# A change to a kernel

A Trainium2 kernel in raw Bass. Each change is traced through the code before it is run; then its result is given, and at the end why.

## The inputs

From the reference program:

~~~python
D_MODEL = 1024
BATCH = 1
SEQ = 256
DEPTH = 1
D_MIX = D_MODEL
D_POOL = D_MIX // 2
D_ATTN = D_MIX - D_POOL
POOL_WINDOWS = (2, 4, 8, 16)
N_POOL_GROUPS = len(POOL_WINDOWS)
POOL_GROUP_DIM = D_POOL // N_POOL_GROUPS
HEAD_DIM = 64
N_HEADS = D_ATTN // HEAD_DIM
DILATION_PAIRS = ((128, 1), (512, 4), (2048, 16))
Q_BLOCK = 128
D_PROJ_IN = D_POOL + 3 * D_ATTN
D_FF = 2816
N_MOD = 9
EPS = 1e-6
DEPTH_2 = 2
N_MIXERS = 2
N_HEADS_2 = D_MODEL // HEAD_DIM
MIX_WIDTH = N_HEADS_2 * HEAD_DIM
N_KV_A = max(1, N_HEADS_2 // 8)
N_KV_B = max(1, N_HEADS_2 // 4)
WINDOW = 128
MOBA_BLOCK = 256
MOBA_TOPK = 3
MOBA_Q_CHUNK = 16
ROPE_THETA = 10000.0
NORM_EPS = 1e-5
NEG = -1e30
N_LAYERS_A = (DEPTH_2 + 1) // 2
N_LAYERS_B = DEPTH_2 // 2
IN_A = 2 * MIX_WIDTH + 2 * N_KV_A * HEAD_DIM
IN_B = 2 * MIX_WIDTH + 2 * N_KV_B * HEAD_DIM
_drawn_inputs = setup_inputs
def setup_inputs(seed=0):
    out = dict(first_inputs(seed))
    for name, value in second_inputs(seed + 1).items():
        if name != "x":
            out[name + "_2"] = value
    return out
def setup_inputs(seed=0):
    import zlib
    import numpy as np
    out = dict(_drawn_inputs(seed))
    spreads = {}
    factors = {'b_ada': 2.69,
     'g_ffn1': 7.367,
     'g_mix': 4.872,
     'pool_scale': 5.284,
     'g_ffn2': 7.279,
     'norm_g_2': 8.0,
     'sinks_a_2': 5.317,
     'final_g_2': 2.943}
    for name, (base, spread) in spreads.items():
        noise = np.random.default_rng([zlib.crc32(name.encode()), seed]).standard_normal(out[name].shape)
        drawn = base * np.exp(spread * noise) if base else spread * noise
        out[name] = jnp.asarray(drawn.astype(out[name].dtype))
    for name, factor in factors.items():
        out[name] = (out[name] * factor).astype(out[name].dtype)
    return out
~~~

## The kernel

This version passes the check below. Parts that the changes do not touch are left out, as marked.

~~~python
from contextlib import ExitStack
import numpy as np
import concourse.bass as bass
from concourse import mybir
F32 = mybir.dt.float32
F32R = mybir.dt.float32r
ALU = mybir.AluOpType
ACT = mybir.ActivationFunctionType
AX_X = mybir.AxisListType.X
P = 128
S = 256
D = 1024
# ... lines 13 to 17 left out
NS = 3
# ... lines 19 to 48 left out
        w = 2 ** (g + 1)
        out[:, C_COUNT + 16 * g:C_COUNT + 16 * (g + 1)] = w / np.minimum(np.arange(16) + 1, w)
    return out
MIX_NORM = {"pool": 1, "window": 4, "causal": 5}
STAT = {4: 3, 5: 4}
def mixer_plan():
    u, p, r, h, g, y, z = 3 * FB, 0, 0, 0, 0, 0, 0
    mods = 20
    plans = {}
    for name in ("pool", "window", "causal"):
        steps = []
# ... lines 60 to 86 stand in the diff
                    y += 1
                else:
# ... lines 89 to 95 stand in the diff
                h += 4
            elif kind == "MOD":
                st["h"] = h
            elif kind == "TPV":
# ... lines 100 to 109 stand in the diff
            steps.append(st)
        for st, after in zip(steps, steps[1:]):
            st["next"] = after
        if name == "pool":
            u += 3 * FB
        plans[name] = steps
    assert u == 3 * FB + 12 + 3 * FB + 13 + 14
    return plans, u
PLANS, UNITS = mixer_plan()
BY_ROWS = range(19, 32)
ADA_SLOT = {a: 1 if 9 <= a < 19 else a % 2 for a in range(MOD_START, MOD_UNITS)}
ADA_SLOT.update({a: (0, 2, 1)[(a - 19) % 3] for a in BY_ROWS})
# ... lines 122 to 132 left out
RESIDUAL = {1: 0, 2: 1, 3: 2, 5: 3}
def build(nc, x, c, w_ada, b_ada, g_ffn1, w1_gate, w1_up, w1_down, g_mix, w_in, w_pool, pool_scale, w_out,
          g_ffn2, w2_gate, w2_up, w2_down, g_final, norm_g_2, w_in_a_2, sinks_a_2, w_in_b_2, w_out_2,
          final_g_2, shape_consts, out):
    with ExitStack() as ctx:
        def sb(name, shape, dt=F32):
            return ctx.enter_context(nc.sbuf_tensor(name, shape, dt))
        def sem(name):
            return ctx.enter_context(nc.semaphore(name))
        raw = sb("raw", [P, NS, UNIT])
        whi = sb("whi", [P, NS, UNIT], F32R)
        wlo = sb("wlo", [P, NS, UNIT], F32R)
# ... lines 145 to 158 left out
        kraw = sb("kraw", [P, 2, S])
        kd = sb("kd", [P, 4, S])
# ... lines 161 to 183 left out
        rcol = sb("rcol", [P, 2])
# ... lines 185 to 191 left out
        acc = [ctx.enter_context(nc.psum_tensor(f"acc{i}", [P, 512], F32)) for i in range(4)]
# ... lines 193 to 225 left out
        landed = [sem(f"landed{s}") for s in range(NS)]
        hi_done = sem("hi_done")
        lo_done = sem("lo_done")
# ... lines 229 to 259 left out
        plain_sums = sem("plain_sums")
        plain_mm = sem("plain_mm")
        plain_std = sem("plain_std")
        t_done = sem("t_done")
        nhi_done = sem("nhi_done")
        nlo_done = sem("nlo_done")
        silu_done = sem("silu_done")
        hid_done = sem("hid_done")
        hhi_done = sem("hhi_done")
        hlo_done = sem("hlo_done")
# ... lines 270 to 275 stand in the diff
        kd_done = sem("kd_done")
        pooled = sem("pooled")
        alibi_done = sem("alibi_done")
        sc_done = sem("sc_done")
        sm_read = sem("sm_read")
        nm_done = sem("nm_done")
        ex_done = sem("ex_done")
        p_done = sem("p_done")
        tp_done = sem("tp_done")
        pt_done = sem("pt_done")
# ... lines 286 to 308 left out
        in_w = {"pool": by_chunk(w_in[0]), "window": by_chunk(w_in_a_2[0]), "causal": by_chunk(w_in_b_2[0])}
        out_w = {"pool": by_chunk(w_out[0]), "window": by_chunk(w_out_2[0]), "causal": by_chunk(w_out_2[1])}
        first_col = {"pool": dict(U=0, Q=512, K=1024, V=1536), "window": dict(Q=0, KV=1024, Z=1280),
                     "causal": dict(Q=0, K=1024, V=1280, Z=1536)}
# ... lines 313 to 319 left out
        def head_place(mixer, local):
            kv = {"pool": local // 2, "window": local // 8, "causal": local // 4}[mixer]
            v = {"pool": local, "window": local // 8, "causal": local // 4}[mixer]
            return local % 2, kv, HD * v
        @block.sync
        def _(sp):
            def load_unit(u, view, add=0, reps=None):
                if u >= NS or reps is not None:
                    sp.wait_ge(lo_done, u - NS + 1 + (3 * reps if reps is not None else 0))
                sp.dma_start(raw[:, u % NS, :].rearrange("p (c n) -> p c n", c=view.shape[1]),
                             view).then_inc(landed[u % NS], 16)
# ... lines 331 to 353 left out
            for f in range(2):
# ... lines 355 to 361 left out
                first = f == 0
                if first:
# ... lines 364 to 370 left out
                for start, end in ((1, 4), (4, FB - 1)) if first else ((0, 4), (4, FB - 1)):
                    with sp.Fori(start, end) as j:
# ... lines 373 to 376 left out
                        if first:
                            load_ada(10, reps=j - 1)
                    if end == 4 and first:
                        sp.dma_start(consts[:, P:C_END], shape_consts[:, P:C_END]).then_inc(tables_in, 16)
                        load_ada(19)
                        load_ada(20)
                    elif end == 4:
                        load_ada(34)
                        load_ada(35)
                load_unit(base + 32, down[:, 2 * (FB - 1):2 * FB, :])
                if first:
                    sp.dma_start(wpool[:, :, :], w_pool[0].rearrange("g c d -> c g d")).then_inc(wpool_in, 16)
                    ada_after = {3 * FB: (21,), 3 * FB + 2: (22,), 3 * FB + 3: (23,), 3 * FB + 4: (24,), 3 * FB + 5: (25,),
                                 3 * FB + 6: (26,), 3 * FB + 7: (27,), 3 * FB + 8: (28,), 3 * FB + 9: (29,),
# ... lines 391 to 397 stand in the diff
                            load_unit(st["u"], out_w[name][:, :, n * UC:(n + 1) * UC])
                        else:
                            at = first_col[name][st["kind"]] + n * UC
                            load_unit(st["u"], in_w[name][:, :, at:at + UC])
                        for a in ada_after.get(st["u"], ()):
                            load_ada(a)
                if first:
                    sp.dma_start(fgain[:, :], final_g_2.rearrange("(a n) -> a n", a=1).to_broadcast([P, D])
                                 ).then_inc(late_in, 16)
                    sp.dma_start(sinks[:, :], sinks_a_2.to_broadcast([P, 16])).then_inc(late_in, 16)
# ... lines 408 to 413 left out
        def _(pool):
# ... lines 415 to 423 left out
            def add_squares(k):
                for m in range(1, 4):
# ... lines 426 to 428 left out
                    first = sq[:, 0] if m == 1 else std[:, :]
                    nc.gpsimd.tensor_tensor(std[:, :], first, sq[:, m], ALU.add).then_inc(sqs_done, 1)
# ... lines 431 to 466 left out
            for st in PLANS["pool"]:
                if st["kind"] == "U":
                    pool.wait_ge(job_out, st["p"] + 1)
                    pooling(2 * st["i"])
                    pooling(2 * st["i"] + 1)
                elif st["kind"] == "SC":
# ... lines 473 to 486 left out
        def _(act):
            def high(u, reps=None, by=None):
                if u >= UNITS:
                    return
                n = 16 * (u // NS + 1)
                act.wait_ge(landed[u % NS], n + 16 * reps if reps is not None else n)
                nc.scalar.activation(whi[:, u % NS], raw[:, u % NS], ACT.Copy).then_inc(hi_done, 1)
# ... lines 494 to 510 left out
            def input_high(k, chunks=range(DC)):
                for m in chunks:
                    act.wait_ge(res_done, DC * (3 if k == 4 else 5) + m + 1)
                    nc.scalar.activation(nhi[:, m], hT[:, m], ACT.Copy, scale=input_gain(k, m)).then_inc(nhi_done, 1)
# ... lines 515 to 526 left out
            def job(st):
                kind, i, mixer = st["kind"], st["i"], st["mixer"]
                if kind == "Z":
# ... lines 530 to 532 left out
                bank = acc[st["p"] % 2]
                pair = bank[:, :].rearrange("p (b n) -> p b n", b=2)
                if kind == "U":
                    ins = nc.scalar.activation(tmp[:, 2 * i:2 * i + 2, 8:8 + S], pair, ACT.Copy)
                elif kind == "K":
                    to = kd[:, 2 * i:2 * i + 2] if mixer == "pool" else kraw[:, :, :]
                    ins = nc.scalar.activation(to, pair, ACT.Copy)
                elif kind == "V" and mixer == "pool":
                    ins = nc.scalar.activation(vv[:, :, UC * i:UC * (i + 1)], pair, ACT.Copy)
                elif kind == "V":
                    act.wait_ge(rcol_done, 2)
                    for b in range(2):
# ... lines 545 to 551 stand in the diff
                    for b in range(2):
                        ins = nc.scalar.activation(vv[:, b, 0:P], bank[:, S + b * P:S + (b + 1) * P], ACT.Copy,
                                                   scale=rcol[:, b:b + 1])
                elif kind == "Q":
                    ins = nc.scalar.activation(qT[:, :, :] if mixer == "pool" else qraw[:, :, :], pair, ACT.Copy,
                                               scale=SCALE)
                elif kind == "Z":
                    if i:
                        act.wait_ge(og_done, z_pairs[mixer] + 2 * i)
                    ins = nc.scalar.activation(sz[:, :, :], pair, ACT.Tanh, scale=0.5)
                else:
                    if i:
                        act.wait_ge(ylo_done, st["y"])
                    for n in range(2):
                        ch = 48 + 2 * i + n
                        ins = nc.scalar.activation(kraw[:, n], pair[:, n], ACT.Copy, scale=gainT[:, ch:ch + 1])
                ins.then_inc(job_out, 1)
                if kind == "Z" or (kind == "Q" and st["next"]["kind"] == "TPV") or (kind == "V" and st["next"]["kind"] == "SC"):
                    return
                if kind == "W":
                    act.wait_ge(job_out, st["p"] + 1)
                    nc.scalar.activation(yhi[:, 2 * i:2 * i + 2], kraw[:, :, :], ACT.Copy).then_inc(yhi_done, 1)
                elif kind != "KV":
                    high(st["u"] + NS)
                if kind == "K" and mixer == "causal":
                    deviation(STAT[5])
                    load_exp()
            def duplicate(st):
                act.wait_ge(rope_done, st["r"] + 1)
                for half in range(2):
                    for src in range(2):
                        if st["mixer"] == "window":
                            to, of = kd[64 * half:64 * half + 64, src], kraw[64 * src:64 * src + 64, 0]
                        else:
                            to, of = kd[64 * half:64 * half + 64, src::2], kraw[64 * src:64 * src + 64, :]
                        ins = nc.scalar.activation(to, of, ACT.Copy)
                ins.then_inc(kd_done, 1)
                if st["mixer"] == "window":
                    act.wait_ge(plain_mm, 1)
                    nc.scalar.activation(std[:, :], ss_ps, ACT.Sqrt, bias=tiny[:, 0:1], scale=1.0 / D).then_inc(plain_std, 1)
                    load_exp()
            def softmax(st, heads=range(4)):
                for n in heads:
# ... lines 595 to 597 left out
                    if st["mixer"] == "window":
# ... lines 599 to 604 left out
            def probabilities(st, n):
                h = st["h"] + n
                act.wait_ge(tp_done, h + 1)
                nc.scalar.activation(probT[:, h % 2], tp[h % 2][:, 0:SW], ACT.Copy).then_inc(pt_done, 1)
            def outputs(st, early):
                if not early:
# ... lines 611 to 614 left out
                for n in range(2):
                    g = st["g"] + n
                    act.wait_ge(og_done, g + 1)
                    nc.scalar.activation(yhi[:, y_chunk(st, n)], og[:, g % 2], ACT.Copy).then_inc(yhi_done, 1)
            def mixer(name):
                before = None
                for st in PLANS[name]:
                    if st["kind"] == "Q" and st["next"]["kind"] == "TPV":
                        probabilities(st["next"], 0)
                        probabilities(st["next"], 1)
                        if before["kind"] == "SC" and name != "pool":
                            high(before["after"] + NS)
                    if st["kind"] == "Z" or st["kind"] == "V" and st["next"]["kind"] == "SC":
# ... lines 628 to 635 stand in the diff
                            job(before)
                            softmax(st, (2, 3))
                            st["after"] = before["u"]
                            if before["kind"] == "V" or st["next"]["kind"] != "Q":
                                high(before["u"] + NS)
                        else:
                            softmax(st)
                            high(st["late"] + NS)
                    elif st["kind"] == "TPV":
                        early = before["kind"] == "Q"
                        outputs(st, early)
                        if early and name == "pool":
                            st["next"]["late"] = before["u"]
                        elif early:
                            high(before["u"] + NS)
                    elif st["kind"] in ("OUTB", "OUT"):
                        j = st["i"]
                        if name == "causal":
                            act.wait_ge(fin_mm, j + 1)
                        else:
                            k = MIX_NORM[name] + 1
                            act.wait_ge(delta, DC * RESIDUAL[k] + 2 * j + 2)
# ... lines 658 to 663 left out
                        if j < 3 or name == "causal":
                            high(st["u"] + NS)
                    before = st
            def ffn(f):
# ... lines 668 to 675 left out
                def hidden_high(i, reps=None, buf=0):
                    act.wait_ge(hid_done, n0 + i + 1 + (reps if reps is not None else 0))
                    nc.scalar.activation(hid_hi[buf][:, :, :], hidden, ACT.Copy).then_inc(hhi_done, 1)
# ... lines 679 to 741 left out
            mixer("window")
            high(PLANS["causal"][0]["u"] + 2)
            mixer("causal")
# ... lines 745 to 755 left out
        def _(dve):
# ... lines 757 to 761 left out
            def low(u, reps=None):
                if u >= UNITS:
                    return
                dve.wait_ge(hi_done, u + 1 + (3 * reps if reps is not None else 0))
                nc.vector.tensor_tensor(wlo[:, u % NS], raw[:, u % NS], whi[:, u % NS].bitcast(F32),
                                        ALU.subtract).then_inc(lo_done, 1)
            def residual(k, chunks=range(DC)):
                for m in chunks:
                    dve.wait_ge(delta, DC * RESIDUAL[k] + 2 * (m // 2) + 2)
                    bank = acc[m // 2] if k in (1, 3) else out_acc[RESIDUAL[k]][m // 2]
                    upd = bank[:, (m % 2) * S:(m % 2 + 1) * S]
# ... lines 773 to 811 left out
            def token_column(k):
                dve.wait_ge(rcol_sum, k - 3)
                nc.vector.tensor_copy(rcol[:, :], rcol_ps).then_inc(rcol_done, 1)
            def plain_inverse():
                dve.wait_ge(plain_std, 1)
                link(nc.vector.reciprocal(rstd3, std[:, :]))
            def first_output(chunks):
                for m in chunks:
                    nc.vector.scalar_tensor_tensor(out=hT[:, m], in0=hT[:, m], scalar=gainT[:, gain_col[3] + m:gain_col[3] + m + 1],
                                                   in1=rstd3, op0=ALU.mult, op1=ALU.mult).then_inc(res_done, 1)
# ... lines 822 to 863 left out
                    nc.vector.scalar_tensor_tensor(out=tn[:, m % 4], in0=hT[:, m], scalar=norm_gain(0, m),
                                                   in1=rstd[:, :], op0=ALU.mult, op1=ALU.mult).then_inc(t_done, 1)
                for m in (2 * i, 2 * i + 1):
                    dve.wait_ge(nhi_done, m + 1)
                    nc.vector.scalar_tensor_tensor(out=nlo[:, m], in0=tn[:, m % 4], scalar=norm_shift(0, m),
                                                   in1=nhi[:, m].bitcast(F32), op0=ALU.add,
                                                   op1=ALU.subtract).then_inc(nlo_done, 1)
            def job(st):
                if st["kind"] == "W":
                    dve.wait_ge(yhi_done, st["y"] + 1)
# ... lines 874 to 886 stand in the diff
                    src, ps = kraw[:, 0], rot_ps[:, 0:S]
                    a, b, to, co, si = rope_c[:, 0], rope_s[:, 0], kraw[:, 0], cos_r, sin_r
                else:
                    src = kraw[:, :, :] if st["kind"] == "ROTK" else qraw[:, :, :]
                    ps = rot_ps[:, :].rearrange("p (b n) -> p b n", b=2)
                    a, b, co, si = rope_c, rope_s, cos2, sin2
                    to = kraw[:, :, :] if st["kind"] == "ROTK" else qT[:, :, :]
                nc.vector.tensor_tensor(a, src, co, ALU.mult).then_inc(dve_step, 1)
                dve.wait_ge(rot_done, st["r"] + 1)
                steps[0] += 1
                link(nc.vector.tensor_tensor(b, ps, si, ALU.mult))
                nc.vector.tensor_tensor(to, a, b, ALU.add).then_inc(rope_done, 1)
            def masked_max(st, n):
# ... lines 900 to 905 left out
                else:
                    at = C_WIN if st["mixer"] == "window" else C_CAUSAL
# ... lines 908 to 914 left out
                if st["mixer"] == "window":
# ... lines 916 to 920 left out
            def divide(st, n):
# ... lines 922 to 924 left out
                if st["mixer"] == "window":
# ... lines 926 to 940 left out
                        ins = nc.vector.scalar_tensor_tensor(out=og[:, g % 2], in0=o, scalar=0.5, in1=sz[:, n],
                                                             op0=ALU.mult, op1=ALU.mult)
                    ins.then_inc(og_done, 1)
                    ch = y_chunk(st, n)
                    dve.wait_ge(yhi_done, st["y"] + n + 1)
                    nc.vector.tensor_tensor(ylo[:, ch], og[:, g % 2], yhi[:, ch].bitcast(F32),
                                            ALU.subtract).then_inc(ylo_done, 1)
            def mixer(name):
                before, query = None, None
                for st in PLANS[name]:
# ... lines 951 to 969 stand in the diff
                                scale_z(before)
                            divide(st, 1)
                            masked_max(st, 2)
                            if before["kind"] == "Z":
                                gate(before)
                        else:
                            divide(st, 0)
                            masked_max(st, 2)
                            divide(st, 1)
# ... lines 979 to 991 stand in the diff
                            residual(MIX_NORM[name] + 1, range(2 * st["i"], 2 * st["i"] + 2))
                        if name == "window":
                            input_low(5, 2 * st["i"])
                            input_low(5, 2 * st["i"] + 1)
                        if st["i"] < 3 or name == "causal":
                            low(st["u"] + NS)
                    elif kind == "ROW":
                        copy_late_row(st["i"])
                    elif kind == "MOD":
                        mod_out(st["i"], mod2_ps if st["i"] == 30 else mod3_ps)
                    before = st
# ... lines 1003 to 1006 left out
            def gate(st):
                dve.wait_ge(job_out, st["p"] + 1)
                pair = acc[st["p"] % 2][:, :].rearrange("p (b n) -> p b n", b=2)
                nc.vector.scalar_tensor_tensor(out=sz[:, :, :], in0=sz[:, :, :], scalar=1.0, in1=pair, op0=ALU.add,
                                               op1=ALU.mult).then_inc(z_done, 1)
            def ffn(f):
# ... lines 1013 to 1025 left out
                low(base + 3)
                dve.wait_ge(ffn_used, done + 2)
                hidden_product(0)
                low(base + 4)
# ... lines 1030 to 1033 left out
                for start, end in ((0, FB - 2),) if f == 0 else ((0, 2), (2, 6), (6, FB - 2)):
                    with dve.Fori(start, end) as j:
                        u = base + 2
                        low(u + 3, reps=j)
                        dve.wait_ge(ffn_used, 3 * j + (done + 4))
                        hidden_product(1, reps=j)
                        low(u + 4, reps=j)
                        hidden_low(1, reps=j)
                        low(u + 5, reps=j)
# ... lines 1043 to 1052 left out
                low(u + 3)
# ... lines 1054 to 1056 left out
                low(u + 4)
                if f == 0:
                    low(u + 5)
# ... lines 1060 to 1069 left out
                else:
# ... lines 1071 to 1075 left out
                    low(u + 5)
# ... lines 1077 to 1094 left out
            for i in range(4):
                if i:
                    copy_row(2 * i)
                if i == 3:
                    low(0)
# ... lines 1100 to 1102 left out
            low(1)
            low(2)
            ffn(0)
            normalise(1)
            low(FFN_UNIT[0] + 3 * FB + 2)
# ... lines 1108 to 1112 left out
            low(FFN_UNIT[1] + 2)
            ffn(1)
            low(FFN_UNIT[1] + 3 * FB + 2)
            dve.wait_ge(late_in, 32)
            dve.wait_ge(cols_done, 1)
            mixer("window")
            low(PLANS["causal"][0]["u"] + 2)
            mixer("causal")
# ... lines 1121 to 1131 left out
        def _(pe):
            mm = nc.tensor.matmul
            def split_product(to, stat_hi, stat_lo, mov_hi, mov_lo, first, last):
                mm(to, stat_hi, mov_hi, start=first, stop=False, skip_group_check=True)
                mm(to, stat_hi, mov_lo, start=False, stop=False, skip_group_check=True)
                return mm(to, stat_lo, mov_hi, start=False, stop=last, skip_group_check=True)
            def sum_squares(k, m, first, last=False):
# ... lines 1139 to 1143 left out
                mm(ss_ps, ones[:, :], src, start=first, stop=last).then_inc(ss_done, 1)
# ... lines 1145 to 1184 left out
            def project(bank, slot, k=None, chunks=(0, 1), over=range(DC)):
                hi, lo = rows8(whi, slot), rows8(wlo, slot)
                order = [(m, ch) for m in chunks for ch in range(DC)]
                if k is not None:
                    order = [(m, ch) for ch in over for m in chunks]
                for m, ch in order:
# ... lines 1191 to 1193 left out
                    ins = split_product(bank[:, m * S:(m + 1) * S], hi[:, ch, at], lo[:, ch, at],
                                        nhi[:, ch], nlo[:, ch], ch == 0 and (k is None or m == 0), ch == DC - 1)
                return ins
            def project_rows(bank, slot, col, width, at0):
                hi, lo = rows8(whi, slot), rows8(wlo, slot)
                for b in range(2):
                    for ch in range(DC):
                        tok = slice(b * P, (b + 1) * P)
                        to = bank[:, at0 + b * width:at0 + (b + 1) * width]
                        w = slice(col, col + width)
                        mm(to, nhi[:, ch, tok], hi[:, ch, w], start=(ch == 0), stop=False, skip_group_check=True)
                        mm(to, nhi[:, ch, tok], lo[:, ch, w], start=False, stop=False, skip_group_check=True)
                        ins = mm(to, nlo[:, ch, tok], hi[:, ch, w], start=False, stop=(ch == DC - 1),
                                 skip_group_check=True)
                return ins
            def job(st):
                kind, p = st["kind"], st["p"]
                if p >= 2:
                    pe.wait_ge(job_out, p - 1)
# ... lines 1213 to 1223 stand in the diff
                    pe.wait_ge(wpool_in, 16)
                    for n in range(2):
                        g = 2 * st["i"] + n
                        ins = mm(bank[:, n * S:(n + 1) * S], wpool[:, g], tmp[:, g, 8:8 + S], start=True, stop=True)
                    ins.then_inc(job_done, 1)
                    return
                u = st["u"]
                pe.wait_ge(lo_done, u + 1)
                k = MIX_NORM[st["mixer"]] if st["first"] else None
# ... lines 1233 to 1243 stand in the diff
                elif kind == "Q" and st["next"]["kind"] == "TPV":
                    project(bank, u % NS, chunks=(0,))
                    if st["mixer"] == "pool":
                        pe.wait_ge(macc_done, 28)
                        pe.wait_ge(mod_done, 26)
                    transposes(st["next"], 0)
                    transposes(st["next"], 1)
                    ins = project(bank, u % NS, chunks=(1,))
                elif kind == "Z":
                    if st["mixer"] == "window" and st["i"] == 0:
# ... lines 1254 to 1256 left out
                    project(bank, u % NS, chunks=(0,))
                    scores(st["next"], (0, 1))
                    ins = project(bank, u % NS, chunks=(1,))
                else:
                    ins = project(bank, u % NS, k)
                ins.then_inc(job_done, 1)
                if st["first"] and st["mixer"] != "pool":
                    for n, m in enumerate((None, 4, 5, 6, 7)):
                        sum_squares(STAT[k], m, n == 0, n == 4)
            def token_columns(k):
                pe.wait_ge(rstd_done, k - 3)
                for b in range(2):
# ... lines 1269 to 1275 stand in the diff
                    pe.wait_ge(sm_read, st["h_before"])
                if st["kind"] == "ROTK" and st["mixer"] == "window":
                    mm(rot_ps[:, 0:S], rotation, kraw[:, 0], start=True, stop=True).then_inc(rot_done, 1)
                else:
                    src = kraw if st["kind"] == "ROTK" else qraw
                    mm(rot_ps[:, :], rotation, src[:, :, :].rearrange("p b n -> p (b n)"), start=True,
                       stop=True).then_inc(rot_done, 1)
            def scores(st, heads):
                if st["mixer"] == "pool":
                    pe.wait_ge(job_out, st["q"] + 1)
                    pe.wait_ge(mod_done, st["mods"])
                else:
                    pe.wait_ge(rope_done, st["rots"])
                    pe.wait_ge(kd_done, 1 if st["mixer"] == "window" else 2)
# ... lines 1290 to 1306 left out
            def values(st, pair):
# ... lines 1308 to 1311 left out
                if st["mixer"] == "window" and st["local"] == 0:
# ... lines 1313 to 1322 left out
            def attend(st, early):
                if not early:
# ... lines 1325 to 1329 left out
                if st["next"]["kind"] == "ROTQ":
                    rotate(st["next"])
# ... lines 1332 to 1335 left out
            def out_product(st, j, m, chunks, first, last):
                hi, lo = rows8(whi, st["u"] % NS), rows8(wlo, st["u"] % NS)
                at = slice(m * P, (m + 1) * P)
                for ch in chunks:
                    if j == 0 and m == 0:
                        y_ready(st, ch)
                    to = out_acc[RESIDUAL[MIX_NORM[st["mixer"]] + 1]][j]
                    ins = split_product(to[:, m * S:(m + 1) * S], hi[:, ch, at], lo[:, ch, at], yhi[:, ch],
                                        ylo[:, ch], first and ch == chunks[0], last and ch == chunks[-1])
                return ins
            def out_rows(st, j, b, chunks, last):
                hi, lo = rows8(whi, st["u"] % NS), rows8(wlo, st["u"] % NS)
                tok = slice(b * P, (b + 1) * P)
                to = out_acc["last"][j][:, b * S:(b + 1) * S]
                for ch in chunks:
                    if j == 0 and b == 0:
                        y_ready(st, ch)
                    mm(to, yhi[:, ch, tok], hi[:, ch], start=False, stop=False, skip_group_check=True)
                    mm(to, yhi[:, ch, tok], lo[:, ch], start=False, stop=False, skip_group_check=True)
                    ins = mm(to, ylo[:, ch, tok], hi[:, ch], start=False, stop=last and ch == chunks[-1],
                             skip_group_check=True)
                return ins
            def residual_rows(j):
                for b in range(2):
                    for n in range(2):
                        at = b * S + n * P
                        mm(out_acc["last"][j][:, at:at + P], hT[:, 2 * j + n, b * P:(b + 1) * P], ident,
                           start=(b == 0 and n == 0), stop=False, skip_group_check=True)
            def out_step(st, before):
                kind, last_layer = st["kind"], st["mixer"] == "causal"
                j = st["i"]
                k = MIX_NORM[st["mixer"]] + 1
                early, late = range(0, 6), range(6, 8)
# ... lines 1369 to 1391 stand in the diff
                    return
                if kind == "OUTA":
                    out_product(st, 0, 0, early, True, False)
                    if st["mixer"] == "pool":
# ... lines 1396 to 1404 stand in the diff
                    for m in range(2):
                        out_product(st, j, m, range(DC), True, True).then_inc(delta, 1)
                        if k == 2:
                            sums_within(k, 2 * j + m)
            def mixer(name):
                before = None
                for st in PLANS[name]:
                    kind = st["kind"]
                    if st.get("job"):
                        job(st)
                    elif kind in ("ROTK", "ROTQ"):
                        if before["kind"] != "TPV":
                            rotate(st)
                    elif kind == "SC":
                        if st["next"]["kind"] == "OUTA" and name == "pool":
                            scores(st, (0, 1))
                        else:
# ... lines 1422 to 1428 stand in the diff
                    elif kind == "MOD":
                        ps = mod3_ps
                        if st["i"] == 30:
                            sums_after(2)
                            pe.wait_ge(sm_read, st["h"])
                            ps = mod2_ps
                        pe.wait_ge(mod_done, st["i"])
                        mod_sum(st["i"], ps[:, 0:2])
                        mod_sum(st["i"] + 1, ps[:, 2:4])
                    before = st
            def ffn(f):
                base, n0, k = FFN_UNIT[f], FB * f, FFN_NORM[f]
                def gate(u, i, reps=None, norm=None):
                    add = reps if reps is not None else 0
                    pe.wait_ge(lo_done, u + 1 + 3 * add)
                    if n0 + i > 0:
                        pe.wait_ge(silu_done, n0 + i + add)
                    if norm == 0:
                        project(sc[0], u % NS, norm, over=range(0, 2))
                        pair_sums(3)
                    project(sc[0], u % NS, norm, over=range(2 if norm == 0 else 0, DC)).then_inc(ffn_used, 1)
                def up(u, i, reps=None):
                    add = reps if reps is not None else 0
                    pe.wait_ge(lo_done, u + 1 + 3 * add)
                    if n0 + i > 0:
                        pe.wait_ge(hid_done, n0 + i + add)
                    project(sc[1], u % NS).then_inc(ffn_used, 1)
                def down(u, i, reps=None, buf=0):
                    add = reps if reps is not None else 0
                    hi, lo = rows2(whi, u % NS), rows2(wlo, u % NS)
                    first = reps is None and i == 0
                    pe.wait_ge(lo_done, u + 1 + 3 * add)
                    pe.wait_ge(hlo_done, n0 + i + 1 + add)
                    for m in range(DC):
                        for n in range(2):
                            at = slice(m * P, (m + 1) * P)
                            ins = split_product(acc[m // 2][:, (m % 2) * S:(m % 2 + 1) * S], hi[:, n, at], lo[:, n, at],
                                                hid_hi[buf][:, n], hid_lo[buf][:, n],
                                                first and m % 2 == 0 and n == 0, False)
# ... lines 1468 to 1484 left out
                for m, ins in down(base + 32, FB - 1, buf=1):
                    ins.then_inc(delta, 1)
# ... lines 1487 to 1521 left out
            mixer("window")
            mixer("causal")
tnum = {0: 0, 1: 1, 2: 2, 4: 3, 5: 4}
z_pairs = {"window": 4, "causal": 12}
def y_chunk(st, n):
    return st["local"] // 2 + n + (4 if st["mixer"] == "pool" else 0)
def heads_before_rotations():
    done = 0
    for name in ("pool", "window", "causal"):
        for st in PLANS[name]:
            if st["kind"] == "TPV":
                done = st["h"] + 4
            elif st["kind"] in ("ROTK", "ROTQ"):
# ... lines 1535 to 1554 left out
~~~

## The check

Each version is built for the chip and then run in the instruction-level simulator with its race detector on. The run must end, and the outputs must be finite and agree with the reference within bounds. A version can fail by a data race, a semaphore race, a deadlock, NaN or inf, wrong values, a read of memory that it has not written, or a refusal by the build. The simulator fills memory that was never written with NaN and refuses most reads of bytes that still belong to an earlier tile. The race detector takes semaphore waits and drains, with what follows from them, as order. Queue order serves between TensorE's matmuls and transposes, except in the row-tile case below; on another engine it does not order a compute instruction's write after an earlier compute instruction's read, whatever the distance. It also counts as data races, when nothing orders them, two engines on one PSUM bank and 32-partition quadrant, reads included; two matmuls from different row tiles of one tiling mode into one bank and quadrant; and two Pool instructions in which different Q7 cores both read or both write the same 16 partitions, the cores being counted from each operand's start partition. A wait on an engine's compute instruction covers its earlier compute instructions. Most reads of SBUF or PSUM bytes last written under another tensor's name are refused, padding included.

## Change 1, to the kernel above

~~~diff
--- before.py
+++ after.py
@@ -60,27 +60,27 @@
         first_job, first_head, first_pair, first_y, first_rot = p, h, g, y, r
         if name == "pool":
             order = ["U0", "ROW20", "U1", "ROW21", "K0", "MOD20", "ROW22", "K1", "ROW23", "V0", "MOD22", "ROW24",
-                     "Q0", "ROW25", "W0", "MOD24", "ROW26", "W1", "ROW27", "V1", "SC0", "Q1", "TPV0", "SC1", "OUTA",
+                     "Q0", "ROW25", "W0", "MOD24", "ROW26", "W1", "ROW27", "V1", "SC0", "Q1", "TPV0", "SC1", "OUTA", "OUTC",
                      "TPV1", "OUTB", "MOD26", "ROW28", "OUT1", "ROW29", "OUT2", "MOD28", "ROW30", "OUT3", "ROW31",
                      "MOD30"]
         else:
-            order = ["KV0", "Q0"] if name == "window" else ["K0", "V0", "Q0"]
-            order += ["ROTK", "ROTQ", "Z0", "SC0"]
+            order = ["KV0", "ROTK", "Q0"] if name == "window" else ["K0", "Q0", "ROTK", "V0"]
+            order += ["ROTQ", "Z0", "SC0"]
             for i in range(1, 4):
                 order += [f"Q{i}", f"TPV{i - 1}", "ROTQ", f"Z{i}", f"SC{i}"]
-            order += ["OUTA", "TPV3", "OUTB", "OUT1", "OUT2", "OUT3"]
+            order += ["OUTA", "OUTC", "TPV3", "OUTB", "OUT1", "OUT2", "OUT3"]
         for what in order:
             kind, i = what.rstrip("0123456789"), what.lstrip("ABCDEFGHIJKLMNOPQRSTUVWXYZ")
             i = int(i) if i else 0
             st = dict(kind=kind, i=i, mixer=name)
             if kind in ("U", "K", "V", "KV", "Q", "Z", "W"):
-                st.update(job=True, p=p, first=p == first_job)
+                st.update(job=True, p=p, first=p == first_job, second=p == first_job + 1)
                 if kind == "Q":
                     q = p
                 p += 1
                 st["zs"] = z if kind == "Z" and i else 0
                 st["z"] = z
-                st["rcol"] = name != "pool" and kind == "Q" and i == 0
+                st["rcol"] = kind == {"pool": "", "window": "Q", "causal": "V"}[name] and i == 0
                 z += kind == "Z"
                 if kind == "W":
                     st["y"] = y
@@ -89,7 +89,7 @@
                     st["u"] = u
                     u += 1
             elif kind in ("ROTK", "ROTQ"):
-                st.update(r=r, p=p - 1 if kind == "ROTQ" else first_job)
+                st.update(r=r, p=q if kind == "ROTQ" else first_job)
                 r += 1
             elif kind == "SC":
                 st.update(h=h, local=h - first_head, rots=r, mods=mods, q=q)
@@ -100,10 +100,10 @@
                 st.update(h=first_head + 4 * i, g=g, y=y, local=4 * i)
                 g += 2
                 y += 2
-            elif kind in ("OUTA", "OUTB", "OUT"):
-                st["u"] = u
+            elif kind in ("OUTA", "OUTB", "OUTC", "OUT"):
+                st["u"] = u + (kind == "OUTC")
                 st["first_y"] = first_y
-                if kind != "OUTA":
+                if kind in ("OUTB", "OUT"):
                     u += 1
             st["jobs"] = p
             st["zs_all"] = z
@@ -270,6 +270,7 @@
         delta = sem("delta")
         job_done = sem("job_done")
         job_out = sem("job_out")
+        k_out = sem("k_out")
         z_done = sem("z_done")
         rot_done = sem("rot_done")
         rope_done = sem("rope_done")
@@ -391,7 +392,7 @@
                                  3 * FB + 10: (30,), 3 * FB + 11: (31,)}
                 for name in ("pool",) if first else ("window", "causal"):
                     for st in PLANS[name]:
-                        if "u" not in st or st["kind"] == "OUTA":
+                        if "u" not in st or st["kind"] in ("OUTA", "OUTC"):
                             continue
                         n = st["i"] if st["kind"] != "OUTB" else 0
                         if st["kind"] in ("OUTB", "OUT"):
@@ -545,7 +546,7 @@
                         ins = nc.scalar.activation(vv[:, b, UC * i:UC * (i + 1)], pair[:, b], ACT.Copy,
                                                    scale=rcol[:, b:b + 1])
                 elif kind == "KV":
-                    nc.scalar.activation(kraw[:, 0], bank[:, 0:S], ACT.Copy)
+                    nc.scalar.activation(kraw[:, 0], bank[:, 0:S], ACT.Copy).then_inc(k_out, 1)
                     deviation(STAT[4])
                     high(st["u"] + NS)
                     act.wait_ge(rcol_done, 1)
@@ -628,8 +629,10 @@
                         pass
                     elif st.get("job"):
                         job(st)
-                    elif st["kind"] == "ROTK":
+                    elif st["kind"] == "ROTK" and name == "causal":
                         duplicate(st)
+                    elif st["kind"] == "ROTQ" and name == "window" and before["i"] == 0:
+                        duplicate(PLANS[name][1])
                     elif st["kind"] == "SC":
                         if before["kind"] in ("Z", "V"):
                             softmax(st, (0, 1))
@@ -874,13 +877,16 @@
                     i = st["i"]
                     nc.vector.tensor_tensor(ylo[:, 2 * i:2 * i + 2], kraw[:, :, :], yhi[:, 2 * i:2 * i + 2].bitcast(F32),
                                             ALU.subtract).then_inc(ylo_done, 1)
-                elif st["kind"] == "Q" and st["next"]["kind"] in ("TPV", "ROTK") or st["next"]["kind"] == "SC":
+                elif st["kind"] == "Q" and st["next"]["kind"] in ("TPV", "ROTK", "ROTQ") or st["next"]["kind"] == "SC":
                     pass
                 else:
                     low(st["u"] + NS)
             def rope(st):
                 one = st["mixer"] == "window" and st["kind"] == "ROTK"
-                dve.wait_ge(job_out, st["p"] + 1)
+                if one:
+                    dve.wait_ge(k_out, 1)
+                else:
+                    dve.wait_ge(job_out, st["p"] + 1)
                 if st["r"]:
                     dve.wait_ge(rope_done, st["r"])
                 if one:
@@ -951,19 +957,28 @@
                     kind = st["kind"]
                     if kind == "Q":
                         query = st
-                    if kind == "V" and name == "causal" or kind == "Q" and name == "window" and st["rcol"]:
+                    if st.get("rcol"):
                         token_column(MIX_NORM[name])
+                        if name == "window":
+                            low(st["u"] - 1 + NS)
                     if st.get("first") and name != "pool":
                         token_scales(MIX_NORM[name])
-                    if st.get("job"):
+                    if kind == "KV" or kind == "V" and name == "causal":
+                        pass
+                    elif st.get("job"):
                         job(st)
-                    elif kind in ("ROTK", "ROTQ"):
+                    elif kind == "ROTK":
                         rope(st)
-                        if kind == "ROTQ":
-                            low(query["u"] + NS)
+                    elif kind == "ROTQ" and query["i"] == 0:
+                        rope(st)
+                        low(query["u"] + NS)
+                        if name == "causal":
+                            low(query["u"] + 1 + NS)
                     elif kind == "SC":
                         masked_max(st, 0)
                         masked_max(st, 1)
+                        if before["kind"] == "Z" and before["i"]:
+                            low(query["u"] + NS)
                         if before["kind"] in ("Z", "V"):
                             divide(st, 0)
                             if before["kind"] == "Z":
@@ -979,13 +994,14 @@
                         masked_max(st, 3)
                         divide(st, 2)
                         divide(st, 3)
+                        if name == "window" and before["i"] == 0:
+                            plain_inverse()
+                        elif name == "window" and before["i"] < 3:
+                            first_output(range(4 * before["i"] - 4, 4 * before["i"]))
                         low((before if before["kind"] in ("Z", "V") else query)["u"] + NS)
-                        if name == "window":
-                            if before["i"] == 0:
-                                plain_inverse()
-                            elif before["i"] < 3:
-                                first_output(range(4 * before["i"] - 4, 4 * before["i"]))
                     elif kind == "TPV":
+                        if st["next"]["kind"] == "ROTQ":
+                            rope(st["next"])
                         outputs(st)
                     elif kind in ("OUTB", "OUT"):
                         if name != "causal":
@@ -1213,11 +1229,11 @@
                 if st["zs"]:
                     pe.wait_ge(z_done, st["zs"])
                 bank = acc[p % 2]
-                if st["mixer"] == "window" and (st["first"] or st["rcol"]):
+                if st["mixer"] == "window" and (st["first"] or st["second"]):
                     pe.wait_ge(res_done, DC * 3 + 2 * (p % 2) + 2)
                 elif st["mixer"] == "causal" and st["first"]:
                     pe.wait_ge(res_done, DC * 5 + 6)
-                elif st["mixer"] == "causal" and kind == "V":
+                elif st["mixer"] == "causal" and st["second"]:
                     pe.wait_ge(res_done, DC * 5 + 8)
                 if kind == "W":
                     pe.wait_ge(pooled, 2 * st["i"] + 2)
@@ -1233,11 +1249,13 @@
                 if kind == "V" and st["next"]["kind"] == "SC":
                     scores(st["next"], (0, 1))
                 if kind == "V":
+                    if st["rcol"]:
+                        token_columns(MIX_NORM[st["mixer"]])
                     ins = project_rows(bank, u % NS, 0, UC, 0)
                 elif kind == "KV":
                     project(bank, u % NS, k, chunks=(0,))
                     ins = project_rows(bank, u % NS, P, P, S)
-                elif st.get("rcol"):
+                elif st["rcol"]:
                     project(bank, u % NS, chunks=(0,))
                     token_columns(MIX_NORM[st["mixer"]])
                     ins = project(bank, u % NS, chunks=(1,))
@@ -1269,7 +1287,10 @@
                     ins = mm(rcol_ps[:, b:b + 1], rstd[:, b * P:(b + 1) * P], ident[:, 0:1], start=True, stop=True)
                 ins.then_inc(rcol_sum, 1)
             def rotate(st):
-                pe.wait_ge(job_out, st["p"] + 1)
+                if st["mixer"] == "window" and st["kind"] == "ROTK":
+                    pe.wait_ge(k_out, 1)
+                else:
+                    pe.wait_ge(job_out, st["p"] + 1)
                 if st["r"]:
                     pe.wait_ge(rope_done, st["r"])
                 if st["h_before"]:
@@ -1369,23 +1390,27 @@
                 if kind in ("OUTA", "OUT"):
                     pe.wait_ge(lo_done, st["u"] + 1)
                     pe.wait_ge(job_out, st["jobs"] - (kind == "OUTA"))
-                    if kind == "OUT" and st["zs_all"]:
+                elif kind == "OUTC":
+                    pe.wait_ge(lo_done, st["u"] + 1)
+                    pe.wait_ge(job_out, st["jobs"])
+                    if st["zs_all"]:
                         pe.wait_ge(z_done, st["zs_all"])
                 if last_layer:
                     if kind == "OUTA":
                         residual_rows(0)
                         out_rows(st, 0, 0, early, False)
                         out_rows(st, 0, 1, early, False)
-                        pe.wait_ge(job_out, st["jobs"])
-                        pe.wait_ge(z_done, st["zs_all"])
+                        return
+                    if kind == "OUTC":
                         residual_rows(1)
+                        out_rows(st, 1, 0, early, False)
+                        out_rows(st, 1, 1, early, False)
                         return
-                    if kind == "OUTB":
-                        out_rows(st, 0, 0, late, True)
-                        ins = out_rows(st, 0, 1, late, True)
+                    if kind == "OUTB" or j == 1:
+                        out_rows(st, j, 0, late, True)
+                        ins = out_rows(st, j, 1, late, True)
                     else:
-                        if j >= 2:
-                            residual_rows(j)
+                        residual_rows(j)
                         out_rows(st, j, 0, range(DC), True)
                         ins = out_rows(st, j, 1, range(DC), True)
                     ins.then_inc(fin_mm, 1)
@@ -1396,9 +1421,13 @@
                         scores(before, (2, 3))
                     out_product(st, 0, 1, early, False, False)
                     return
-                if kind == "OUTB":
-                    out_product(st, 0, 0, late, False, True).then_inc(delta, 1)
-                    out_product(st, 0, 1, late, False, True).then_inc(delta, 1)
+                if kind == "OUTC":
+                    out_product(st, 1, 0, early, True, False)
+                    out_product(st, 1, 1, early, False, False)
+                    return
+                if kind == "OUTB" or j == 1:
+                    out_product(st, j, 0, late, False, True).then_inc(delta, 1)
+                    out_product(st, j, 1, late, False, True).then_inc(delta, 1)
                 else:
                     if j >= 2:
                         pe.wait_ge(res_done, DC * k + 2 * (j - 1))
@@ -1422,7 +1451,7 @@
                             scores(st, (2, 3) if before["kind"] in ("Z", "V") else range(4))
                     elif kind == "TPV":
                         attend(st, before["kind"] == "Q")
-                    elif kind in ("OUTA", "OUTB", "OUT"):
+                    elif kind in ("OUTA", "OUTB", "OUTC", "OUT"):
                         out_step(st, before)
                     elif kind == "ROW":
                         late_rows(st["i"])
~~~

### Trace

1. The hunks, in order.
- Plan: adds OUTC after OUTA. Window becomes KV0, ROTK, Q0, ROTQ, Z0, SC0. Causal becomes K0, Q0, ROTK, V0, ROTQ, Z0, SC0. `second` is new and `rcol` moves to V0 in causal.
- ROTQ takes `p=q`; OUTC takes `u + 1` without advancing u.
- New semaphore `k_out`.
- Sync: OUTC loads nothing.
- ACT job KV: the copy to `kraw[:, 0]` increments `k_out`.
- ACT mixer: the window `duplicate` moves from ROTK to a ROTQ condition. It touches `kd`, `std`, `kd_done`, `plain_std`.
- DVE rope: `k_out` wait for the window's K; DVE job: a Q before ROTQ skips its `low` too.
- DVE mixer: `low` calls move, and later ropes run inside TPV.
- DVE SC tail: `plain_inverse` and `first_output` come before the last `low`.
- PE job: `second` replaces `rcol` in the window's bank wait and `kind == "V"` in causal's; V calls `token_columns`.
- PE rotate: `k_out` wait.
- PE out_step and mixer: OUTC makes the first six chunks of output bank 1, and OUT1 only the last two.

2. Plan numbers. The pool has 10 jobs, so window has KV0 p=10, Q0 11, Z0 12, Q1 13, Z1 14, Q2 15, Z2 16, Q3 17, Z3 18. Causal has K0 19, Q0 20, V0 21, Z0 22, up to Z3 28. Units are 9+4=13 and 10+4=14, which agrees with the assertion. With O the OUTB unit, OUTA has u=O, OUTC has O+1, OUTB has O and OUT1 has O+1. The plan closes.

3. Can OUTC deadlock on `lo_done >= O+2`? In window O+1 is Q3's unit plus 3. ACT issues high(O) in Q3, high(O+1) at TPV2 and high(O+2) in SC3. DVE issues low(O) at SC2's end, low(O+1) in SC3 after `masked_max(st, 1)`, and low(O+2) at SC3's end. The orders agree. Scores 0 and 1 of SC3 were issued in PE's Z3, ahead of OUTC, so that DVE point is reachable. No cycle.

4. Is OUTC's bank free? Z3 has p=18 in acc[0] and Q3 p=17 in acc[1]. OUTA waits `job_out` for `jobs - 1`; OUTC waits all jobs plus `z_done >= zs_all`, as the old OUT1 did, so the gate's read of Z3's bank is over. The start flag clears the bank once at m=0; m=1 then overwrites where bits are clear, the same form as bank 0. The Trainium skill's page on PSUM says a matmul without `first_mm` overwrites at a clear bit. The `out_acc` mapping is left out, but OUT1 used the same index under the same waits. OUT1 later adds chunks 6 and 7 with first False. Closed on the printed lines.

5. Window start. PE: KV0, sums, rotate on `k_out >= 1`, Q0 chunk 0, `token_columns`, Q0 chunk 1. ACT KV: copy, `deviation`, `high`, wait `rcol_done >= 1`. DVE: scales, rope of K, `token_column`, then `low(KV+3)`. ACT's wait needs DVE past ROTK, which needs PE's rotate, which needs only `k_out` and earlier heads. No cycle. Whether `rot_ps` shares a bank with `ss_ps` or `rcol_ps` is in left-out lines; not decided here.

6. Causal start. K0, Q0, V0 take consecutive units and Sync picks columns by kind. `second` gives Q0 (acc[0]) the `DC * 5 + 8` wait that V0 at p=20 had. V0's `token_columns` precedes `project_rows`, and ACT's V waits `rcol_done >= 2`, supplied by DVE's `token_column(5)` at V. DVE reaches V after ROTK, whose rotate is queued before V on PE. Closed.

7. How often does ACT call the window `duplicate`? The condition is `elif st["kind"] == "ROTQ" and name == "window" and before["i"] == 0:`. The loop ends each step with `before = st`. First ROTQ: before is Q0, i=0, so a call. Second ROTQ: the order is built by `f"Q{i}", f"TPV{i - 1}", "ROTQ"`, so at i=1 it reads Q1, TPV0, ROTQ. Before is TPV0, and `what.lstrip(...)` gives "0", so `before["i"]` is 0 and the call happens again. Third: before is TPV1, i=1, no call. Fourth: TPV2, no call. The call is made twice.

8. What does the second call wait for? `act.wait_ge(rope_done, st["r"] + 1)` with r=0, long met. It then rewrites `kd[64 * half:..., src]` from `kraw`, four instructions, and increments `kd_done` to 2. `plain_mm >= 1` is already met, so `std` is written again and `plain_std` becomes 2. Nothing blocks. The rewritten K values are the same as before, so for `kd` this is not a matter of values.

9. Who reads `kd` then? PE, in Z1, calls `scores(st["next"], (0, 1))` for SC1, waiting `rope_done >= st["rots"]` and `pe.wait_ge(kd_done, 1 ...)`. The count is already 1 from the first call, so that wait does not cover the second writes. Could another wait order them?
- Z1 has p=14 and waits `job_out >= 13`, which is Z0's copy, earlier than the call.
- Its rope wait is met by DVE's rope inside TPV0, needing Q1's `job_out` (13+1=14), also before the call on ACT.
- `lo_done` for Z1's unit comes from high/low(Q0+3), earlier too.
- `attend` at TPV0 can wait on ACT only for work issued before this second `duplicate`.
ACT's next work after the call is SC1's softmax, which depends on those scores, so no left-out wait inside `scores` could take an increment from it without a cycle.

10. The other direction: is the second call after the scores? ACT's TPV0 step waits `og_done` from DVE's `outputs`, which follows PE's attend for TPV0, not Z1. `high(Q1+3)` needs only a landed unit. So PE's reads of `kd` for SC1 and ACT's rewrite are unordered both ways. Equal bytes do not remove the conflict for a race detector. The missing order is present on every schedule.

11. Further effect. Causal scores wait `kd_done >= 2`, now met by the window's second increment, while causal's own duplicate supplies the third. Causal scores may therefore read `kd` before the causal K is copied: stale keys or a further race. It is met later than SC1.

12. Does the second `std` write collide with `plain_inverse`? DVE reads `std` at SC0's end, and ACT waited `og_done` for TPV0, which DVE does after that. Ordered.

13. Weighing. The out projection and the earlier rotations close on printed lines, apart from hidden bank aliases. The first certain fault is ACT's second rewrite of `kd` beside TensorE's scores of SC1. A semaphore finding on `kd_done`, or wrong causal values, ranks behind it. The forecast is a data race on `kd`.

Verdict before the run: it fails with a data race (chance of passing: 5 in 100).

### Result

The version failed with a data race.

~~~text
RaceCondition: Single-core race (core 0)
WRITE(kd) without proper synchronization with prior op READ(kd) which is PE instruction #4360, but this WRITE is only synchronized with PE instructions through #4335.
Prior Instruction I-5008 :  PE Matmult wait:S[sm_read]>=11 out=[dt.float32@sc0_set:[[512, 128], [1, 128]]] in=[dt.float32@kd_set:[[1024, 64], [1, 128]], dt.float32@qT_set:[[512, 64], [1, 128]]] start_tensor_calc=True stop_tensor_calc=True tile_size=(64, 128) tile_position=(0, 0) 
Current Instruction I-985 : ACT Activation wait:S[rope_done]>=1 out=[dt.float32@kd_set:[[1024, 64], [1, 256]]] in=[dt.float32@kraw_set:[[512, 64], [1, 256]], 0, 1, 0] func=ActivationFunctionType.Copy 
~~~

## Trying a fix

Steps 7 to 10 found it: I-985 is the second window `duplicate`, behind `rope_done>=1`; I-5008, PE instruction #4360, is a score read of `kd`, beyond the covered #4335. The condition must ask whether `before` is a Q, since TPV0 also has `i` 0.

~~~diff
--- before.py
+++ after.py
@@ -632,5 +632,5 @@
                     elif st["kind"] == "ROTK" and name == "causal":
                         duplicate(st)
-                    elif st["kind"] == "ROTQ" and name == "window" and before["i"] == 0:
+                    elif st["kind"] == "ROTQ" and name == "window" and before["kind"] == "Q":
                         duplicate(PLANS[name][1])
                     elif st["kind"] == "SC":
~~~

Only the window's first ROTQ follows a Q directly, so `duplicate` runs once there and once in causal. `kd_done` then ends at 2, as causal scores expect, and `plain_std` at 1. No new wait appears. The remaining risk lies in the causal reorder and OUTC, not yet reached when the race stopped the run, and in bank aliases on left-out lines. Their unit, job and wait counts close on the printed lines. Chance of passing: 85 in 100.

The patched version passed the check.

The pass confirms that one `duplicate` in window removes the race and that no other fault stops this version, which was not run on a chip. The patch cures the fault, adds no wait and gives up no part of the change; no other printed line needs mending. The forecast's "OUTC, not yet reached" is too wide: the pool plan's OUTC comes before all of window. It names only the bank aliases as left out, but the computation of `h_before`, which `rotate` waits for, and part of `scores` are left out too.

## Why change 1 failed

The deciding rule is the check's: queue order does not place ACT's write after TensorE's earlier read, so a wait must. A count wait such as `kd_done >= 1` orders the scores behind the first call only, and nothing makes ACT wait for those matmuls. That the matmul belongs to SC1 is likely, from the order. The kernel before the change called `duplicate` only at ROTK, once in window and once in causal.

On a chip the engines are equally unordered, but the reported write copies the same K from `kraw[:, 0]`, so that pair alone likely changes no value. The surplus increment lets causal scores pass `kd_done >= 2` before the causal copy, so stale keys are possible there (not run).

The trace in hindsight. Step 7 decided it by evaluating `before["i"]` for TPV0; steps 9 and 10 hold in finding that neither side orders the other. Steps 4, 5 and 9 rested partly on left-out lines: the `out_acc` mapping, the bank of `rot_ps`, and the waits inside `scores` and `attend`. The pass of the patched version settles the first two for the simulator, and the race message shows that the left-out waits did not order the pair. Step 11's second fault, causal scores released by the window's second increment, was not reached in the failing run; the patched version does not have it, since window raises `kd_done` to 1 and causal to 2.

To carry over. When a call in an unrolled plan is moved under a test on the preceding step, evaluate that test for every step kind that can precede it, and count the calls against the fixed semaphore values their readers wait for.
